# A change to a kernel

A Trainium2 kernel in Tile. Each change is traced through the code before it is run; then its result is given, and at the end why.

## The inputs

From the reference program:

~~~python
D_MODEL = 1024
BATCH = 1
SEQ = 512
DEPTH = 2
GRID_W = 64
CTX_LEN = 256
N_MIXERS = 3
Q_BLOCK = 128
ROPE_BASE = 10000.0
NORM_EPS = 1e-6
DIFF_DH = 64
DIFF_HEADS = D_MODEL // (2 * DIFF_DH)
GQA_DH = 128
GQA_HEADS = D_MODEL // GQA_DH
GQA_KV_HEADS = max(GQA_HEADS // 4, 1)
GQA_GROUP = GQA_HEADS // GQA_KV_HEADS
GLA_HEADS = 4
GLA_DK = D_MODEL // 2
GLA_DV = D_MODEL
GLA_DK_H = GLA_DK // GLA_HEADS
GLA_DV_H = GLA_DV // GLA_HEADS
GLA_GATE_RANK = 16
GLA_TAU = 16.0
GLA_CHUNK = 64
FFN_HIDDEN = ((8 * D_MODEL // 3 + 255) // 256) * 256
N_A = len(range(0, DEPTH, N_MIXERS))
N_B = len(range(1, DEPTH, N_MIXERS))
N_C = len(range(2, DEPTH, N_MIXERS))
kernel_name = 'hybrid_diff_gqa_gla_prefix_dit'
~~~

The reference program's inputs, by name, type and shape:

~~~text
x: float32 [1, 512, 1024]
c: float32 [1, 1024]
ctx: float32 [1, 256, 1024]
c_ctx: float32 [1024]
ada_w: float32 [2, 1024, 6144]
ada_b: float32 [2, 6144]
norm1_g: float32 [2, 1024]
norm2_g: float32 [2, 1024]
ffn_w_gu: float32 [2, 1024, 5632]
ffn_w_down: float32 [2, 2816, 1024]
diff_w_in: float32 [1, 1024, 3072]
diff_w_out: float32 [1, 1024, 1024]
diff_q_norm: float32 [1, 64]
diff_k_norm: float32 [1, 64]
diff_lambda_q1: float32 [1, 64]
diff_lambda_k1: float32 [1, 64]
diff_lambda_q2: float32 [1, 64]
diff_lambda_k2: float32 [1, 64]
diff_subln: float32 [1, 128]
gqa_w_in: float32 [1, 1024, 1536]
gqa_w_out: float32 [1, 1024, 1024]
gqa_q_norm: float32 [1, 128]
gqa_k_norm: float32 [1, 128]
gla_w_in: float32 [0, 1024, 3072]
gla_gate_w1_fwd: float32 [0, 1024, 16]
gla_gate_w2_fwd: float32 [0, 16, 512]
gla_gate_b_fwd: float32 [0, 512]
gla_gate_w1_bwd: float32 [0, 1024, 16]
gla_gate_w2_bwd: float32 [0, 16, 512]
gla_gate_b_bwd: float32 [0, 512]
gla_out_norm: float32 [0, 256]
gla_w_out: float32 [0, 1024, 1024]
~~~

## The kernel

This version passes the check below. Parts that the changes do not touch are left out, as marked.

~~~python
import math
from contextlib import ExitStack, nullcontext
import concourse.bass as bass
import concourse.tile as tile
from concourse import mybir
from concourse.masks import make_identity
from concourse._compat import with_exitstack
F32 = mybir.dt.float32
F32R = mybir.dt.float32r
I32 = mybir.dt.int32
AF = mybir.ActivationFunctionType
ALU = mybir.AluOpType
AX = mybir.AxisListType
PSUM = bass.MemoryType.PSUM
P = 128
D = 1024
KC = D // P
SEQ = 512
CTX = 256
T = SEQ + CTX
NLAT = SEQ // P
NTB = T // P
HID = 2816
NHC = HID // P
PIECE = 2
DEPTH = 2
EPS = 1e-6
GRID_W = 64
ROPE_BASE = 10000.0
DIFF_DH = 64
DIFF_HEADS = D // (2 * DIFF_DH)
GQA_DH = 128
GQA_HEADS = D // GQA_DH
GQA_KV = max(GQA_HEADS // 4, 1)
GQA_GROUP = GQA_HEADS // GQA_KV
LAMBDA_INIT = 0.8 - 0.6 * math.exp(-0.3 * 0)
# ... lines 37 to 44 left out
):
    nc = tc.nc
    V, S, G, PE = nc.vector, nc.scalar, nc.gpsimd, nc.tensor
    def dma(dst, src, pin=False):
        d = nc.sync.dma_start(dst, src)
        if pin:
            tc.keep_in_program_order(d)
    const = ctx.enter_context(tc.tile_pool(name="const", bufs=1))
    rawp = ctx.enter_context(tc.tile_pool(name="rawp", bufs=3))
    small = ctx.enter_context(tc.tile_pool(name="small", bufs=3))
    adap = ctx.enter_context(tc.tile_pool(name="adap", bufs=2))
    psum = {
        name: ctx.enter_context(tc.tile_pool(name=f"ps{name}", bufs=2, space=PSUM, reuse_waits="tile"))
        for name in "SPT"
    }
    def raw_tile(name, k, n):
        t = rawp.tile([P, 2048], F32, tag="raw", name=name)
        return t[:, : k * n].rearrange("p (k n) -> p k n", k=k)
    def ps2(name):
        return psum["S"].tile([P, 2, 512], F32, tag="psS", name=name)
    def psb(name, pool="P"):
        return psum[pool].tile([P, 512], F32, tag=f"ps{pool}", name=name)
    pools = {}
    def slab(tag, dt, name, k=1):
        pool, bufs = pools[tag]
        t = pool.tile([P, 2048], dt, tag=tag, name=name, bufs=bufs)
        return t if k == 1 else t.rearrange("p (k n) -> p k n", k=k)
    def split(hi, lo, src, parts=1):
        S.copy(hi, src)
        n = src.shape[-1] // parts
        for i in range(parts):
            ns = slice(i * n, i * n + n)
            if len(src.shape) == 2:
                G.tensor_sub(lo[:, ns], src[:, ns], hi[:, ns])
            else:
                G.tensor_sub(lo[:, :, ns], src[:, :, ns], hi[:, :, ns])
    def split_psum(hi, lo, src):
        S.copy(hi, src)
        V.tensor_sub(lo, src, hi)
    def mm3(ps, lhi, llo, rhi, rlo, start, stop):
        PE.matmul(ps, lhi, rhi, start=start, stop=False)
        PE.matmul(ps, lhi, rlo, start=False, stop=False)
        PE.matmul(ps, llo, rhi, start=False, stop=stop)
    def rsqrt_newton(r, m):
        V.tensor_mul(m, m, r)
        V.scalar_tensor_tensor(m, m, -0.5, r, op0=ALU.mult, op1=ALU.mult)
        V.scalar_tensor_tensor(r, m, 1.5, r, op0=ALU.add, op1=ALU.mult)
    def rstd_start(ss, n, width, name):
        m = small.tile([P, width], F32, tag=f"m{width}", name=f"m_{name}")
        r = small.tile([P, width], F32, tag=f"r{width}", name=f"r_{name}")
        V.tensor_scalar(m, ss, 1.0 / n, EPS, op0=ALU.mult, op1=ALU.add)
        S.activation(r, m, AF.Ln)
        S.activation(r, r, AF.Exp, scale=-0.5)
        return m, r
    def rstd_act(ss, n, width, name):
        m, r = rstd_start(ss, n, width, name)
        rsqrt_newton(r, m)
        return r
    def x_src(tb):
        return x_in[0, tb * P : (tb + 1) * P, :] if tb < NLAT else ctx_in[0, (tb - NLAT) * P : (tb - NLAT + 1) * P, :]
    class Part:
        def __init__(self, tiles, c0=0, n=None):
            self.tiles, self.cols, self.per = tiles, slice(c0, None if n is None else c0 + n), KC // len(tiles)
        def k(self, k, cols=None):
            return self.tiles[k // self.per][:, k % self.per, cols or self.cols]
        def q(self, q):
            k0 = 4 * q % self.per
            return self.tiles[4 * q // self.per][:, k0 : k0 + 4, self.cols]
    class Act:
        def __init__(self, pfx, lat, cx=None):
            self.t = {}
            self.t[0] = [Part([slab(t, F32R, f"{pfx}lat{h}{q}", 4) for q, t in enumerate(ts)]) for h, ts in zip("hl", lat)]
            if cx:
                self.t[1] = [Part([slab(t, F32R, f"{pfx}ctx{h}", KC)]) for h, t in zip("hl", cx)]
        def blk(self, tb):
            s, o = (0, tb) if tb < NLAT else (1, tb - NLAT)
            return [Part(t.tiles, o * P, P) for t in self.t[s]]
    h0_es = ExitStack()
    h0p = h0_es.enter_context(tc.tile_pool(name="h0p", bufs=2, side="right", reuse_waits="tile"))
    class Act0(Act):
        def __init__(self, pfx):
            self.t = {0: [], 1: []}
            for x in "hl":
                t = h0p.tile([P, KC * T], F32R, tag="h", name=f"{pfx}{x}")
                lat_ = t[:, : KC * SEQ].rearrange("p (k n) -> p k n", k=KC)
                self.t[0].append(Part([lat_[:, :4], lat_[:, 4:]]))
                self.t[1].append(Part([t[:, KC * SEQ :].rearrange("p (k n) -> p k n", k=KC)]))
    h0 = Act0("h0")
    apw_es = ExitStack()
    apw = apw_es.enter_context(tc.tile_pool(name="apw", bufs=1, side="right", reuse_waits="tile"))
    ape_es = ExitStack()
    ap_e = ape_es.enter_context(tc.tile_pool(name="ape", bufs=1, reuse_waits="tile"))
    ap_v = ape_es.enter_context(tc.tile_pool(name="apv", bufs=1, reuse_waits="tile"))
    es = ExitStack()
    npool = es.enter_context(tc.tile_pool(name="np0", bufs=2, reuse_waits="tile"))
    tb_order = [4, 5, 0, 1, 2, 3]
    xt0 = {tb: npool.tile([P, D], F32, tag="xt", name=f"xt{tb}") for tb in tb_order[:2]}
    R_C, R_CC, R_SUB = 0, 8, 16
    rows_c = npool.tile([P, P], F32, tag="rowsc", name="rows_c", bufs=1)
# ... lines 144 to 146 left out
    for tb in tb_order[:2]:
        dma(xt0[tb], x_src(tb))
    ident = const.tile([P, P], F32, name="ident")
    make_identity(nc, ident)
    identr = const.tile([P, P], F32R, name="identr")
    V.tensor_copy(identr, ident)
    ones_m = const.tile([P, P], F32, name="ones_m")
    V.memset(ones_m, 1.0 / P)
    selcol = const.tile([P, 2], F32, name="selcol")
    V.reduce_sum(selcol, ident.rearrange("p (j s) -> p s j", j=4)[:, 0:2, :], axis=AX.X)
    R_N1, R_N2, R_B = 0, 16, 32
    colsc = const.tile([P, 17], F32, name="colsc")
# ... lines 159 to 161 left out
    cols = const.tile([P, P], F32, name="cols")
    cond = const.tile([P, KC, 32], F32, name="cond")
# ... lines 164 to 170 left out
    sub_col = const.tile([P, 1], F32, name="sub_col")
    V.tensor_scalar(sub_col, colsc[:, R_SUB : R_SUB + 1], 1.0 - LAMBDA_INIT, None, op0=ALU.mult)
    mod = [const.tile([P, 48, 2], F32, name=f"mod{l}") for l in range(DEPTH)]
    modA = const.tile([P, DEPTH, 2, KC, 2], F32, name="modA")
    def gate_load(which):
        g = slab("gate", F32, f"gate0{which}", 2)
        for s in range(2):
            dma(g[:, s, :], grow0[which, s].partition_broadcast(P))
        gates[0, which] = g
    def ada_gate(j):
        ev = ada_mm(0, j, "P")
        row = adap.tile([P, 512], F32, tag="adaev", name=f"adarow0_{j}")
        dma(row[0:2, :], ada_b[0, j * 512 : j * 512 + 512].partition_broadcast(2))
        ps = psb(f"ps_adag0_{j}")
        PE.matmul(ps[0:2, :], selcol, ev, start=True, stop=True)
        V.tensor_add(row[0:2, :], row[0:2, :], ps[0:2, :])
        dma(grow0[j // 6, :, (j % 2) * 512 : (j % 2) * 512 + 512], row[0:2, :])
    def ada_steps(l, j, cs, pool, tag, accs):
        accs += [pool.tile([P, 512], F32, tag=tag, name=f"adacc{l}_{j}_{s}") for s in cs]
# ... lines 190 to 200 left out
    def ada_acc(*args):
        accs = []
        for _ in ada_steps(*args, accs):
            pass
        return accs
    def ada_cols(l, j, accs):
        n = len(accs)
        ps = psb(f"ps_adac{l}_{j}")
        for i in range(4):
            for x, acc in enumerate(accs):
                PE.matmul(ps[:, i * n + x : i * n + x + 1], acc[:, i * P : (i + 1) * P], ones_m[:, 0:1], start=True, stop=True)
        b0 = R_B + l * 48 + 4 * j
        V.scalar_tensor_tensor(
            mod[l][:, 4 * j : 4 * j + 4, :n], ps[:, : 4 * n].rearrange("p (i s) -> p i s", i=4), float(P),
            cols[:, b0 : b0 + 4].unsqueeze(2).to_broadcast([P, 4, n]), op0=ALU.mult, op1=ALU.add)
        if j in (3, 9):
            ada_scale(l, j // 6, ns=n)
    def ada_row(l, j, dst, acc):
        row = adap.tile([P, 512], F32, tag="adaev", name=f"adarow{l}_{j}")
        dma(row[0:1, :], ada_b[l : l + 1, j * 512 : j * 512 + 512])
        ps = psb(f"ps_adar{l}_{j}")
        PE.matmul(ps[0:1, :], ones_m[:, 0:1], acc, start=True, stop=True)
        V.scalar_tensor_tensor(row[0:1, :], ps[0:1, :], float(P), row[0:1, :], op0=ALU.mult, op1=ALU.add)
        dma(dst, row[0:1, :])
    def ada_mm(l, j, bank, wp=()):
        ps = psb(f"ps_ada{l}_{j}", bank)
        for half in range(2):
            if half in wp:
                w = npool.tile([P, 4, 512], F32, tag="aw", name=f"adaw{l}_{j}_{half}", bufs=4)
# ... lines 230 to 237 left out
        ev = adap.tile([P, 512], F32, tag="adaev", name=f"adaev{l}_{j}")
        (S.copy if bank == "P" else V.tensor_copy)(ev, ps)
        return ev
    def ada_chunk(l, j, ev=None, bank="P", wp=()):
        if ev is None:
            ev = ada_mm(l, j, bank, wp)
        pt = psb(f"ps_adat{l}_{j}", bank)
        for i in range(4):
            PE.transpose(pt[:, i * P : (i + 1) * P], ev[:, i * P : (i + 1) * P], ident)
        m = mod[l][:, 4 * j : 4 * j + 4, :]
        V.reduce_sum(
            m, pt.rearrange("p (i g s) -> p i s g", i=4, g=4)[:, :, 0:2, :], axis=AX.X)
        V.tensor_add(m, m, cols[:, R_B + l * 48 + 4 * j : R_B + l * 48 + 4 * j + 4].unsqueeze(2).to_broadcast([P, 4, 2]))
    def ada_scale(l, which, k0=0, nk=KC, ns=2):
        a = modA[:, l, which, k0 : k0 + nk, :ns]
        sc = mod[l][:, 24 * which + 8 + k0 : 24 * which + 8 + k0 + nk, :ns]
        r0 = (R_N1, R_N2)[which] + l * KC + k0
        V.scalar_tensor_tensor(
            a, sc, 1.0, cols[:, r0 : r0 + nk].unsqueeze(2).to_broadcast([P, nk, ns]),
            op0=ALU.add, op1=ALU.mult)
    def norm_a(xs, xt, tb, l, which):
        nm = f"{l}{which}{tb}"
        ss = small.tile([P, 1], F32, tag="ss", name=f"ss{nm}")
        S.activation(xs, xt, AF.Square, accum_out=ss)
        r = rstd_act(ss, D, 1, f"n{nm}")
        V.tensor_scalar(xs, xt, r, None, op0=ALU.mult)
        return xs
    def norm_t(xs, tb, l, which, banks=None):
        pts = []
        for q in range(2):
            nm = f"pt{l}{which}{tb}{q}"
            if banks:
                pt = psb(nm, banks)
            else:
                pt = psb(nm, "T") if q or l + which == 2 else ps2(nm)[:, 0, :]
            pts.append(pt.rearrange("p (k n) -> p k n", n=P))
            for k in range(4):
                PE.transpose(pts[q][:, k, :], xs[:, (4 * q + k) * P : (4 * q + k + 1) * P], ident)
        return pts
    last_v, last_s, last_m = [None], [None], [None]
    def norm_mod(xs, src, tb, l, which, nv=4):
        s = 0 if tb < NLAT else 1
        ht = xs.rearrange("p (k n) -> p k n", n=P)
# ... lines 281 to 290 left out
        return ht
    def norm_m(xs, src, tb, l, which, hi, lo, nv=4):
        ht = norm_mod(xs, src, tb, l, which, nv)
        for q in range(2):
            qs = slice(q * 4, q * 4 + 4)
            last_s[0] = S.copy(hi.q(q), ht[:, qs, :])
            last_v[0] = (V if q else G).tensor_sub(lo.q(q), ht[:, qs, :], hi.q(q))
    def norm_b(xs, tb, l, which, hi, lo, banks=None):
        norm_m(xs, norm_t(xs, tb, l, which, banks), tb, l, which, hi, lo)
    class Forms:
        def __init__(self, l, halves, tiles):
            self.l, self.halves, self.tiles, self.ht, self.late = l, halves, tiles, {}, []
        def put(self, name, j, src, eng):
            if name not in self.tiles:
                self.late.append((name, j, src, eng))
                return
            t, cs = self.tiles[name], slice(j * P, j * P + P)
            S.copy(t[:, 0, :, cs], src)
            last_v[0] = eng.tensor_sub(t[:, 1, :, cs], src, t[:, 0, :, cs])
        def rest(self, tiles):
            self.tiles.update(tiles)
            for a in sorted(self.late, key=lambda a: a[0]):
                self.put(*a)
        def done(self, xs, tb, banks=None):
            ht = norm_mod(xs, norm_t(xs, tb, self.l, 1, banks), tb, self.l, 1)
            half = 0 if tb in self.halves[0] else 1
# ... lines 317 to 333 left out
    def o_weights(wt, tags, w_dram, nm, ch):
        for kp in range(2):
            w = raw_tile(f"wo{nm}{ch}{kp}", 4, 512)
            dma(w, w_dram[kp * 512 : kp * 512 + 512, ch * 512 : ch * 512 + 512].rearrange("(k p) n -> p k n", p=P))
            hi, lo = [slab(tags[ch][kp], F32R, f"wo{x}{nm}{ch}{kp}", 4) for x in "hl"]
            for ks in (slice(0, 2), slice(2, 4)):
                split(hi[:, ks, :], lo[:, ks, :], w[:, ks, :], 2)
            wt[ch, kp] = (hi, lo)
    def o_acc(wt, act, ch, tb, ks, nm):
        ah, al = act.blk(tb)
        ps = psb(f"pso{nm}{ch}{tb}")
        for k in ks:
            hi, lo = wt[ch, k // 4]
            mm3(ps, ah.k(k), al.k(k), hi[:, k % 4, :], lo[:, k % 4, :], k == ks[0], k == ks[-1])
        return ps
    def out_proj(wt, tags, xt, act, tbs, w_dram, g, nm, after, part):
        for ch in range(2):
            if (ch, 0) not in wt:
                o_weights(wt, tags, w_dram, nm, ch)
            for tb in tbs if ch else [t for t in tbs if t not in part] + list(part):
# ... lines 354 to 357 left out
                tmp = xtp.tile([P, 512], F32, tag="xtmp", name=f"xo{nm}{ch}{tb}")
# ... lines 359 to 366 left out
    def ffn(l, xt, act, tbs, g, tags, mid, before, extra, after):
# ... lines 368 to 371 left out
        def down(pi, acts, wd, tbs=tbs):
            for tb in tbs:
                s = 0 if tb < NLAT else 1
                ts_ = slice(tb * P, (tb + 1) * P)
                for ch in range(2):
# ... lines 377 to 381 left out
                    tmp = xtp.tile([P, 512], F32, tag="xtmp", name=f"xd{l}_{pi}_{tb}_{ch}")
# ... lines 383 to 390 left out
        def ada_job():
            if job:
                with tc.issue_after(last[0].ins):
                    job[0][1](job[1])
                job.clear()
            if extra:
                job.append(extra.pop(0))
                with tc.issue_after(last_v[0].ins):
                    job.append(job[0][0]())
        wraw = {}
        def load(hc):
            if hc < NHC:
                w = wraw[hc] = raw_tile(f"gu{l}_{hc}", KC, 256)
                for u in range(2):
                    c0 = u * HID + hc * P
                    dma(w[:, :, u * P : u * P + P], w_gu[l, :, c0 : c0 + P].rearrange("(k p) n -> p k n", p=P))
                if hc % PIECE == 0:
                    wraw[hc, "d"] = raw_tile(f"wd{l}_{hc}", PIECE, D)
                    dma(wraw[hc, "d"], w_down[l, hc * P : (hc + PIECE) * P, :].rearrange("(k p) n -> p k n", p=P))
        st = {}
        def stage(hc):
            nm = f"{l}_{hc}"
            load(hc + 1)
            whi, wlo = [slab(tags["gu"][hc % 2], F32R, f"gu{x}{nm}", KC) for x in "hl"]
            split(whi, wlo, wraw[hc])
            return whi, wlo, ps2(f"psgu{nm}"), psb(f"psgc{nm}", "T") if ncx else None
        def gu_mm(hc, u, segs):
            whi, wlo, plat, pcx = st[hc]
            us = slice(u * P, u * P + P)
            for k in range(KC):
                for w_, x_ in ((whi, 0), (whi, 1), (wlo, 0)):
                    for kind, sl_ in segs:
                        o = pcx[:, u * CTX : u * CTX + CTX] if kind else plat[:, u, sl_]
                        last[0] = PE.matmul(
                            o, w_[:, k, us], act.t[kind][x_].k(k, sl_),
                            start=(k == 0 and x_ == 0 and w_ is whi), stop=(k == KC - 1 and w_ is wlo))
        def early(hc, segs):
            for c_ in segs:
# ... lines 429 to 440 left out
        load(0)
        for pi, piece in enumerate(pieces):
            for ci, hc in enumerate(piece):
                if hc not in st:
                    st[hc] = stage(hc)
# ... lines 446 to 449 left out
                elif hc > 1 or ncx:
                    for u in range(2):
                        gu_mm(hc, u, sum(segs, []) + [(0, slice(0, SEQ))])
                        if u == 0 and hc > 2:
                            ada_job()
                else:
# ... lines 456 to 458 left out
                def cx(u):
                    return pcx[:, u * CTX : u * CTX + CTX]
# ... lines 461 to 476 left out
                S.copy(acts[0][ci], sl)
                if hc == NHC - 1 and l + 1 < DEPTH:
                    tc.keep_in_program_order(S.preload_act_table_set("natural_log_exp_and_others"))
                last_v[0] = V.tensor_sub(acts[1][ci], sl, acts[0][ci])
                with tc.issue_after(last_s[0].ins) if pi == 1 else nullcontext():
                    split(wd[0][:, ci, :], wd[1][:, ci, :], wr[:, ci, :])
                if pending is not None:
                    if before is not None:
                        before()
                        before = None
                    cut = len(tbs) - (2 if pi == len(pieces) - 1 else 0)
                    if ci == 0:
                        down(*pending, tbs[:cut])
                    elif cut < len(tbs):
                        down(*pending, tbs[cut:])
            pending = (pi, acts, wd)
        down(*pending)
    RHS = {1: "b11", 2: "b21", 3: "b22", 4: "t4", 5: "t1", 6: "t2", 7: "t3"}
    PLEAD = 7
    def product_order():
        o = [(0, 1), None, (0, 2), (1, 1), (1, 2), None, (2, 1), (2, 2), (0, 5), (0, 6), (0, 3), (0, 7), (1, 5), (0, 4), (1, 6), (1, 3), (1, 7)]
        o += [(1, 4), (2, 5), (2, 6), (2, 3), (2, 7)]
        for h in range(3, NHC):
            o += [(h, 1), (h - 1, 4), (h, 2), (h, 5), (h, 6), (h, 3), (h, 7)]
        return o + [(NHC - 1, 4)]
    def ffn_up(l, F, ev_tile, st_tile, a_dram, adds, mid, step):
        th = len(F.halves[0]) * P
        order = product_order()
        raw, wq, wform, ev, psA, psC = {}, [], {}, {}, {}, {}
        def load(hc):
            if hc < NHC and hc not in raw:
                w = raw[hc] = raw_tile(f"gu{l}_{hc}", KC, 256)
                for u in range(2):
                    c0 = u * HID + hc * P
                    dma(w[:, :, u * P : u * P + P], w_gu[l, :, c0 : c0 + P].rearrange("(k p) n -> p k n", p=P))
# ... lines 512 to 531 left out
        def put(hc, half, src):
            dma(a_dram[hc, :, half, :], src)
        preps = [e for e in order if e]
        nprep, puts = 0, []
        for hc in range(3):
            load(hc)
        for i, e in enumerate(order):
            if e is None:
                mid()
                continue
            hc, n = e
            while nprep <= min(i + PLEAD, len(preps) - 1):
                prep(*preps[nprep])
                nprep += 1
            while puts and puts[0][0] <= i - 2:
                put(*puts.pop(0)[1:])
            if n == 1:
# ... lines 549 to 554 left out
            for k in range(4):
                for a_, b_ in ((0, 0), (0, 1), (1, 0)):
                    last_m[0] = PE.matmul(
                        ps, w[:, a_, k, :], x[:, b_, k, :],
                        start=(n in (1, 2, 5) and k == 0 and a_ + b_ == 0),
                        stop=(k == 3 and a_ == 1), skip_group_check=n in (3, 4, 6, 7))
            for e_ in {1: (0,), 2: (3,), 5: (2,), 6: (1,), 3: (4,), 7: (5,), 4: ()}[n]:
                ev[hc, e_] = ev_tile(hc, e_)
# ... lines 563 to 587 left out
    def ffn_down(l, xt, halves, g, a_dram, a_tile, banks, lo_eng, after):
        th = len(halves[0]) * P
        seq = [(half, k) for half in range(2) for k in range(NHC)]
        raws, aw, ww = {}, {}, {}
        def load(i):
            if i >= len(seq):
                return
            half, k = seq[i]
            if k % 4 == 0:
                n = min(4, NHC - k)
                r = raws["a", half, k] = raw_tile(f"ar{l}_{half}_{k}", 4, th)[:, :n]
                dma(r, a_dram[k : k + n, :, half, :].rearrange("k p n -> p k n"))
            if k % 2 == 0:
                r = raws["w", half, k] = raw_tile(f"wd{l}_{half}_{k}", 2, D)
                dma(r, w_down[l, k * P : (k + 2) * P, :].rearrange("(k p) n -> p k n", p=P))
        def prep(i):
            if i >= len(seq):
                return
            half, k = seq[i]
            if k % 4 == 0:
# ... lines 608 to 612 left out
                for e in range(n):
                    aw[half, k + e] = (t[:, 0, e], t[:, 1, e])
            r = raws["w", half, k - k % 2][:, k % 2]
            t = slab("w", F32R, f"wd{l}_{half}_{k}x", 2)
# ... lines 617 to 619 left out
        PREP, LOAD, TAIL = 3, 5, 2
# ... lines 621 to 624 left out
        for half, tbs in enumerate(halves):
            ps = {}
            for j, tb in enumerate(tbs):
                b = banks[half][j]
                if b == "S":
# ... lines 630 to 633 left out
            def mms(k, tb, ch):
                j = tbs.index(tb)
                ts_, cs = slice(j * P, j * P + P), slice(ch * 512, ch * 512 + 512)
                a, w = aw[half, k], ww[half, k]
                mm3(ps[tb][ch], a[0][:, ts_], a[1][:, ts_], w[0][:, cs], w[1][:, cs], k == 0, k == NHC - 1)
            for k in range(NHC - TAIL):
# ... lines 640 to 647 left out
            for tb in tbs:
                for ch in range(2):
                    for k in range(NHC - TAIL, NHC):
                        mms(k, tb, ch)
                    s = 0 if tb < NLAT else 1
                    cs = slice(ch * 512, ch * 512 + 512)
                    tmp = xtp.tile([P, 512], F32, tag="xtmp", name=f"xd{l}_{tb}_{ch}")
                    V.tensor_mul(tmp, ps[tb][ch], gates[g][:, s, cs])
                    last_v[0] = V.tensor_add(xt[tb][:, cs], xt[tb][:, cs], tmp)
                    after(tb, ch)
            prep(half * NHC + NHC - 1 + PREP)
    wtile = {}
    WBUF = 7
    def d_load(h):
        for kh in range(2):
            w = raw_tile(f"dw{h}_{kh}", 4, 384)
            for i in range(3):
                dma(
                    w[:, :, i * P : (i + 1) * P],
                    dw_in[0, kh * 512 : kh * 512 + 512, i * D + h * P : i * D + h * P + P].rearrange("(k p) n -> p k n", p=P))
            wtile[h, "raw", kh] = w
    def d_split(h, kq):
        w = wtile[h, "raw", kq // 2][:, 2 * (kq % 2) : 2 * (kq % 2) + 2, :]
        hi = apw.tile([P, 2, 384], F32R, tag="dwh", name=f"dwh{h}_{kq}", bufs=WBUF)
        lo = apw.tile([P, 2, 384], F32R, tag="dwl", name=f"dwl{h}_{kq}", bufs=WBUF)
        S.copy(hi, w)
        for k in range(2):
            (V if h == 1 or h == 0 and k == 0 else G).tensor_sub(lo[:, k, :], w[:, k, :], hi[:, k, :])
        wtile[h, kq] = (hi, lo)
    ctab = ap_e.tile([P, 2, NTB, DIFF_DH], F32, name="ctab")
    stab = ap_e.tile([P, 2, NLAT, DIFF_DH], F32, name="stab")
    g64 = npool.tile([P, 2, DIFF_DH], F32, tag="g64", name="g64", bufs=1)
    def load_rows():
        rows = npool.tile([P, P], F32, tag="rowsn", name="rows_n", bufs=1)
        dma(rows[0:16, :], norm1_g.rearrange("l (k p) -> (l k) p", p=P))
        dma(rows[16:32, :], norm2_g.rearrange("l (k p) -> (l k) p", p=P))
        dma(rows[32:128, :], ada_b.rearrange("l (k p) -> (l k) p", p=P))
        ps = psb("ps_rows", "T")
        PE.transpose(ps[:, :P], rows, ident)
        V.tensor_copy(cols, ps[:, :P])
    lam = const.tile([P, 1], F32, name="lam")
    def load_lam():
        lamv = npool.tile([P, 4, DIFF_DH], F32, tag="lamv", name="lamv", bufs=1)
        for i, v in enumerate((lq1, lk1, lq2, lk2)):
            dma(lamv[:, i, :], v[0].partition_broadcast(P), True)
        lprod = npool.tile([P, 2, DIFF_DH], F32, tag="lprod", name="lprod", bufs=1)
        lsum = small.tile([P, 2], F32, tag="lsum", name="lsum", bufs=1)
        V.tensor_mul(lprod, lamv[:, 0::2, :], lamv[:, 1::2, :])
        V.reduce_sum(lsum, lprod, axis=AX.X)
        S.activation(lsum, lsum, AF.Exp)
        V.tensor_sub(lam, lsum[:, 0:1], lsum[:, 1:2])
        V.tensor_scalar(lam, lam, LAMBDA_INIT, None, op0=ALU.add)
    def rope_tabs():
        rt = raw_tile("rope64t", 2, NLAT * DIFF_DH).rearrange("p c (t d) -> p c t d", d=DIFF_DH)
        dma(rt, rope64, True)
        for i, v in enumerate((dq_norm, dk_norm)):
            dma(g64[:, i, :], v[0].partition_broadcast(P), True)
        G.tensor_scalar(g64[:, 0, :], g64[:, 0, :], DIFF_DH ** -0.5, None, op0=ALU.mult)
        for i in range(2):
            gb = g64[:, i, :].unsqueeze(1)
            G.tensor_mul(ctab[:, i, :NLAT, :], rt[:, 0], gb.to_broadcast([P, NLAT, DIFF_DH]))
            G.tensor_copy(ctab[:, i, NLAT:, :], gb.to_broadcast([P, NTB - NLAT, DIFF_DH]))
            for hf in range(2):
                d_ = stab[:, i].rearrange("p t (a h q) -> p t a h q", a=2, h=2)
                s_ = rt[:, 1].rearrange("p t (a h q) -> p t a h q", a=2, h=2)
                g_ = g64[:, i, :].rearrange("p (a h q) -> p a h q", a=2, h=2)
                G.tensor_mul(
                    d_[:, :, :, hf, :], s_[:, :, :, hf, :],
                    g_[:, :, 1 - hf, :].unsqueeze(1).to_broadcast([P, NLAT, 2, DIFF_DH // 4]))
    def prep(tb):
        xs = norm_a(npool.tile([P, D], F32, tag="xs", name=f"xs{tb}"), xt0[tb], tb, 0, 0)
        pt = norm_t(xs, tb, 0, 0)
        xk = xt0[tb].rearrange("p (q k n) -> p q k n", q=2, n=P)
        V.tensor_copy(xk[:, 0], pt[0])
        S.copy(xk[:, 1], pt[1])
    for tb in tb_order[:2]:
        prep(tb)
    def norm_q(tb, q):
        s = 0 if tb < NLAT else 1
        xk = xt0[tb].rearrange("p (k n) -> p k n", n=P)
        hi, lo = h0.blk(tb)
        qs = slice(4 * q, 4 * q + 4)
        for k in range(4 * q, 4 * q + 4):
            V.tensor_scalar(
                xk[:, k, :], xk[:, k, :], modA[:, 0, 0, k, s : s + 1], mod[0][:, k, s : s + 1],
                op0=ALU.mult, op1=ALU.add)
        S.copy(hi.q(q), xk[:, qs, :])
        G.tensor_sub(lo.q(q), xk[:, qs, :], hi.q(q))
    ev0 = ada_mm(0, 0, "T", (0, 1))
    load_rows()
    ada_chunk(0, 0, ev=ev0, bank="T")
    d_load(0)
    ada_chunk(0, 2, wp=(0, 1), bank="T")
    ada_scale(0, 0, 0, 4)
    for kq in range(4):
        d_split(0, kq)
    for tb in tb_order[:2]:
        norm_q(tb, 0)
    ada_chunk(0, 1, wp=(1,), bank="T")
    ada_chunk(0, 3, wp=(0, 1), bank="T")
    ada_scale(0, 0, 4, 4)
    for tb in tb_order[:2]:
        norm_q(tb, 1)
    for n_, tbs_ in (("x3", (3,)), ("x2", (2,)), ("x01", (0, 1))):
        x2 = raw_tile(n_, len(tbs_), D)
        for e, tb in enumerate(tbs_):
            xt0[tb] = x2[:, e, :]
    for tb in tb_order[2:]:
        dma(xt0[tb], x_src(tb), True)
    rope_tabs()
    load_lam()
    for tb in tb_order[2:]:
        hi, lo = h0.blk(tb)
        if tb % 2 == 0:
            xsl = npool.tile([P, 2, D], F32, tag="aw", name=f"xs{tb}", bufs=4)
        xs = xsl[:, tb % 2, :]
        norm_b(norm_a(xs, xt0[tb], tb, 0, 0), tb, 0, 0, hi, lo)
    es.close()
    dram = ctx.enter_context(tc.tile_pool(name="dram", bufs=1, space=bass.MemoryType.DRAM))
    NSPILL = DIFF_HEADS - 2
    o_spill = [dram.tile([P, T], F32, name=f"ospill{h}") for h in range(NSPILL)]
    es = ExitStack()
    ap = es.enter_context(tc.tile_pool(name="ap", bufs=1, reuse_waits="tile"))
    gates = {}
    grow0 = dram.tile([2, 2, D], F32, name="grow0")
    grow = dram.tile([2, D], F32, name="grow")
    def ada0(j):
        ada_chunk(0, j)
        if j == 9:
            ada_scale(0, 1)
    def mk_ada1(j):
        acc = lambda: ada_acc(1, j, (0, 1) if j < 4 else (0,), adap, "adaev")
        if j // 2 % 3 == 2:
            dst = grow[j // 6 : j // 6 + 1, (j % 2) * 512 : (j % 2) * 512 + 512]
            return acc, lambda accs: ada_row(1, j, dst, accs[0])
        return acc, lambda accs: ada_cols(1, j, accs)
    NB = NTB
    ktile, qtile, vtile, dst, pst, ot = {}, {}, {}, {}, {}, {}
    def d_proj(h, bi):
        tb = tb_order[bi]
        ah, al = h0.blk(tb)
        ps = psb(f"psp{h}_{tb}", "P")
# ... lines 790 to 792 left out
        qk = ap_e.tile([P, 4, DIFF_DH], F32, tag="qk", name=f"qk{h}_{tb}", bufs=2)
        vh = ap_v.tile([P, P], F32R, tag="vh", name=f"vh{h}_{tb}", bufs=18)
        vl = ap_v.tile([P, P], F32R, tag="vl", name=f"vl{h}_{tb}", bufs=18)
# ... lines 796 to 799 left out
    def d_norm(h, bi):
        tb = tb_order[bi]
        qk = dst[h, bi]
        t1 = ap_e.tile([P, 4, DIFF_DH], F32, tag="t1", name=f"t1_{h}_{tb}", bufs=3)
        ss = small.tile([P, 4], F32, tag="ss4", name=f"ss4_{h}_{tb}")
        S.activation(t1, qk, AF.Square)
        V.reduce_sum(ss, t1, axis=AX.X)
        m_, r = rstd_start(ss, DIFF_DH, 4, f"qk{h}_{tb}")
        dst[h, bi] = (qk, t1, m_, r)
    def d_rope(h, bi):
        tb = tb_order[bi]
        qk, t1, m_, r = dst[h, bi]
        rsqrt_newton(r, m_)
        G.tensor_mul(qk, qk, r.unsqueeze(2).to_broadcast([P, 4, DIFF_DH]))
        for i in range(2):
            gs = slice(2 * i, 2 * i + 2)
            G.tensor_mul(t1[:, gs], qk[:, gs], ctab[:, i, tb].unsqueeze(1).to_broadcast([P, 2, DIFF_DH]))
        if tb < NLAT:
            t2 = ap_e.tile([P, 4, DIFF_DH], F32, tag="t2", name=f"t2_{h}_{tb}")
            v5 = lambda t: t.rearrange("p g (a h q) -> p g a h q", a=2, h=2)
            for i in range(2):
                gs = slice(2 * i, 2 * i + 2)
                st = stab[:, i, tb].rearrange("p (a h q) -> p a h q", a=2, h=2)
                for hf in range(2):
                    G.tensor_mul(
                        v5(t2)[:, gs, :, hf, :], v5(qk)[:, gs, :, 1 - hf, :],
                        st[:, :, hf, :].unsqueeze(1).to_broadcast([P, 2, 2, DIFF_DH // 4]))
            G.tensor_add(t1, t1, t2)
        dst[h, bi] = t1
    def d_dup(h, bi):
        tb = tb_order[bi]
        t1 = dst[h, bi]
        khl = ap_e.tile([P, 2, 2, DIFF_DH], F32R, tag="khl", name=f"khl{h}_{tb}", bufs=2)
        qd = ap_e.tile([P, 2, 2, DIFF_DH], F32, tag="qd", name=f"qd{h}_{tb}", bufs=2)
        S.copy(khl[:, :, 0, :], t1[:, 2:4])
        G.tensor_sub(khl[:, :, 1, :], t1[:, 2:4], khl[:, :, 0, :])
        S.copy(qd, t1[:, 0:2].unsqueeze(2).to_broadcast([P, 2, 2, DIFF_DH]))
        dst[h, bi] = (khl, qd)
    def d_tr(h, bi):
        tb = tb_order[bi]
# ... lines 840 to 846 left out
        if (h, s) not in ktile:
            ktile[h, s] = ap.tile([P, 2, (SEQ, CTX)[s]], F32R, tag=f"kst{s}", name=f"kst{h}_{s}", bufs=2)
        S.copy(ktile[h, s][:, :, o * P : (o + 1) * P], pk[:, :256].rearrange("p (m n) -> p m n", m=2))
        qh = ap_e.tile([P, 2, P], F32R, tag="qh", name=f"qh{h}_{tb}", bufs=7)
        ql = ap_e.tile([P, 2, P], F32R, tag="ql", name=f"ql{h}_{tb}", bufs=7)
        split_psum(qh, ql, pk[:, 256:].rearrange("p (m n) -> p m n", m=2))
        qtile[h, tb] = (qh, ql)
    def a_s(h, bi):
        tb = tb_order[bi]
        qh, ql = qtile.pop((h, tb))
        ps2 = []
        if tb < NLAT:
            for m_ in range(2):
                ps = psum["S"].tile([P, 2, 512], F32, tag="psS", name=f"pS{h}_{tb}_{m_}")
                for s in range(2):
                    o = ps[:, 0, :] if s == 0 else ps[:, 1, :CTX]
                    PE.matmul(o, qh[:, m_, :], ktile[h, s][:, m_, :], start=True, stop=False)
                    PE.matmul(o, ql[:, m_, :], ktile[h, s][:, m_, :], start=False, stop=True)
                ps2.append(ps.rearrange("p a n -> p (a n)")[:, :T])
        else:
            ps = psum["S"].tile([P, 2, 512], F32, tag="psS", name=f"pS{h}_{tb}")
            for m_ in range(2):
                PE.matmul(ps[:, m_, :CTX], qh[:, m_, :], ktile[h, 1][:, m_, :], start=True, stop=False)
                PE.matmul(ps[:, m_, :CTX], ql[:, m_, :], ktile[h, 1][:, m_, :], start=False, stop=True)
                ps2.append(ps[:, m_, :CTX])
        pst[h, bi] = ps2
    def a_exp(h, bi):
        tb = tb_order[bi]
        p = [ap.tile([P, T], F32, tag=f"p{i}", name=f"p{h}_{tb}_{i}", bufs=3 - i) for i in range(2)]
        pst[h, bi] = softmax_exp(p, pst[h, bi], T if tb < NLAT else CTX, f"{h}_{tb}")
    def a_comb(h, bi):
        nk = T if tb_order[bi] < NLAT else CTX
        p, l_ = pst[h, bi]
        nm = f"{h}_{bi}"
        rl = small.tile([P, 2], F32, tag="rl2", name=f"rl{nm}")
        V.reciprocal(rl, l_)
        (G if h >= 6 else V).tensor_scalar(p[1][:, :nk], p[1][:, :nk], rl[:, 1:2], lam, op0=ALU.mult, op1=ALU.mult)
        V.scalar_tensor_tensor(
            p[0][:, :nk], p[0][:, :nk], rl[:, 0:1], p[1][:, :nk], op0=ALU.mult, op1=ALU.subtract)
        pst[h, bi] = p[0]
    def kbs_of(bi):
        return list(range(NTB)) if tb_order[bi] < NLAT else list(range(NLAT, NTB))
    def a_tr(h, bi):
        a = pst.pop((h, bi))
        kbs = kbs_of(bi)
        if bi % 2 == 0:
            pst[h, "aT"] = [
                ap.tile([P, NTB, 2 * P], F32R, tag=f"aT{x}", name=f"aT{x}{h}_{bi}") for x in "hl"]
        hi, lo = pst[h, "aT"]
        qs = slice((bi % 2) * P, (bi % 2) * P + P)
        return transpose_probs(a, len(kbs), hi[:, :, qs], lo[:, :, qs], f"{h}_{bi}")
    def a_pv(h, bi):
        hi, lo = pst.pop((h, "aT"))
        kbs = kbs_of(bi)
        po = psb(f"po{h}_{bi}", "T")
        for i, kb in enumerate(kbs):
            vh, vl = vtile[h, kb]
            mm3(po[:, :256], vh, vl, hi[:, i, :], lo[:, i, :], i == 0, i == len(kbs) - 1)
        if bi == 1:
            ot[h] = ap.tile([P, T], F32, tag="o", name=f"o{h}", bufs=2)
        t0 = tb_order[bi - 1] * P
        S.copy(ot[h][:, t0 : t0 + 256], po[:, :256])
    def o_stat(h):
        o = ot[h]
        sq = ap.tile([P, T], F32, tag="sq", name=f"sq{h}")
        S.activation(sq, o, AF.Square)
        ot[h, "n"] = sq
    def o_mean(h):
        sq = ot[h, "n"]
        pm = psum["S"].tile([P, 2, 512], F32, tag="psS", name=f"pm{h}")
        for hf in range(2):
            PE.matmul(pm[:, hf, :384], ones_m, sq[:, hf * 384 : hf * 384 + 384], start=True, stop=True)
        mt = ap.tile([P, T], F32, tag="mt", name=f"mt{h}")
        V.tensor_scalar(mt.rearrange("p (a n) -> p a n", a=2), pm[:, :, :384], EPS, -0.5, op0=ALU.add, op1=ALU.mult)
        ot[h, "n"] = (sq, mt)
    def o_norm1(h):
        sq, mt = ot[h, "n"]
        S.activation(sq, mt, AF.Ln, scale=-2.0)
        S.activation(sq, sq, AF.Exp, scale=-0.5)
    def o_norm2(h):
        sq, mt = ot[h, "n"]
        (G if h >= 5 else V).tensor_mul(mt, mt, sq)
        (G if h >= 5 else V).tensor_mul(mt, mt, sq)
    def o_norm3(h):
        o = ot.pop(h)
        sq, mt = ot.pop((h, "n"))
        V.scalar_tensor_tensor(sq, mt, 1.5, sq, op0=ALU.add, op1=ALU.mult)
        V.scalar_tensor_tensor(o, o, sub_col, sq, op0=ALU.mult, op1=ALU.mult)
        if h < NSPILL:
            dma(o_spill[h], o)
        else:
            for s, sl in ((0, slice(0, SEQ)), (1, slice(SEQ, T))):
                hi, lo = oT.t[s]
                split(hi.k(h), lo.k(h), o[:, sl])
    def softmax_exp(p, ps2, n, nm):
        w = len(ps2)
        mx = small.tile([P, w], F32, tag=f"mx{w}", name=f"mx{nm}")
        l_ = small.tile([P, w], F32, tag=f"l{w}", name=f"l{nm}")
        for i, s in enumerate(ps2):
            V.tensor_reduce(mx[:, i : i + 1], s, axis=AX.X, op=ALU.max, negate=True)
            S.activation(p[i][:, :n], s, AF.Exp, bias=mx[:, i : i + 1], accum_out=l_[:, i : i + 1])
        return p, l_
    def transpose_probs(a, nk, hi, lo, nm, banks="TT"):
        todo = []
        for g0 in range(0, nk, 3):
            g = range(g0, min(g0 + 3, nk))
            pt = psb(f"pat{nm}_{g0}", banks[g0 // 3]).rearrange("p (k n) -> p k n", n=P)
            for i in g:
                PE.transpose(pt[:, i - g0, :], a[:, i * P : (i + 1) * P], ident)
            S.copy(hi[:, g0 : g0 + len(g), :], pt[:, : len(g), :])
            todo.append((lo[:, g0 : g0 + len(g), :], pt[:, : len(g), :], hi[:, g0 : g0 + len(g), :]))
        return todo
    def finish_lo(todo):
        for lo, src, hi in todo:
            V.tensor_sub(lo, src, hi)
    oT = None
    NSLOT = DIFF_HEADS * NB
    LEAD = NB + 1
    if True:
        for n in range(-LEAD, NSLOT + NB + 3):
            m = n + LEAD
            h, bi = divmod(n, NB)
            hm, bm = divmod(m, NB)
            live = 0 <= n < NSLOT
            if bm == 0 and hm + 1 < DIFF_HEADS:
                d_load(hm + 1)
            if live:
                a_s(h, bi)
            if 0 <= m - 2 < NSLOT:
                d_dup(*divmod(m - 2, NB))
            if 0 <= m - 1 < NSLOT:
                d_norm(*divmod(m - 1, NB))
            if live:
                a_exp(h, bi)
            if 0 <= n - 1 < NSLOT:
                a_comb(*divmod(n - 1, NB))
            if 0 <= m - 1 < NSLOT:
                d_rope(*divmod(m - 1, NB))
            if 0 <= n - 3 < NSLOT and n % 2 == 0:
                a_pv(*divmod(n - 3, NB))
            if 0 <= n - 2 < NSLOT:
                finish_lo(a_tr(*divmod(n - 2, NB)))
            if bi == 3 and 1 <= h <= DIFF_HEADS:
                o_stat(h - 1)
            for b_, f_ in ((0, o_norm1), (1, o_norm2), (2, o_norm3)):
                if bi == b_ and 2 <= h <= DIFF_HEADS + 1:
                    f_(h - 2)
            if bm in (0, 1, 2) and hm + 1 < DIFF_HEADS and n < NSLOT:
                d_split(hm + 1, bm)
            if m < NSLOT:
                d_proj(hm, bm)
            if bi == 5 and 1 <= h <= DIFF_HEADS:
                o_mean(h - 1)
            if bm == 5 and hm + 1 < DIFF_HEADS and n < NSLOT:
                d_split(hm + 1, 3)
            if 0 <= m - 2 < NSLOT:
                d_tr(*divmod(m - 2, NB))
# ... lines 1004 to 1007 left out
    s2 = s2_es.enter_context(tc.tile_pool(name="s2", bufs=1, side="right", reuse_waits="tile"))
    pools.update(w=(s2, 4))
    def half_slab(name, dt=F32):
        return s2.tile([P, 1024], dt, tag="fa", name=name, bufs=2)
# ... lines 1012 to 1019 left out
    for h0_ in range(0, NSPILL, 2):
        w = raw_tile(f"ol{h0_}", 2, T)
        for h in (h0_, h0_ + 1):
            dma(w[:, h - h0_, :], o_spill[h])
# ... lines 1024 to 1027 left out
    NPAC = 4
    part = {}
    pac = [half_slab(f"pac{i}").rearrange("p (k n) -> p k n", k=2) for i in range(NPAC // 2)]
    for i, tb in enumerate(tb_order[:NPAC]):
        ps = o_acc(wt, oT, 0, tb, range(NSPILL), "0p")
        part[tb] = pac[i // 2][:, i % 2, :]
        S.copy(part[tb], ps)
    xtp = ctx.enter_context(tc.tile_pool(name="xtp", bufs=2, reuse_waits="tile"))
    s3 = ctx.enter_context(tc.tile_pool(name="s3", bufs=1, reuse_waits="tile"))
    pools.update(gate=(s3, 1), x=(s3, 2), xc=(s3, 1))
    up_es, m_es = ExitStack(), ExitStack()
    bfp = up_es.enter_context(tc.tile_pool(name="bfp", bufs=1, reuse_waits="tile"))
    eva = up_es.enter_context(tc.tile_pool(name="eva", bufs=2, reuse_waits="tile"))
    mp = m_es.enter_context(tc.tile_pool(name="mp", bufs=4, reuse_waits="tile"))
    gate_load(0)
    xt = {}
    for pr in ((4, 5), (0, 1), (2, 3)):
        t = slab("xc" if pr[0] == 4 else "x", F32, f"x{pr[0]}", 2)
        for e, tb in enumerate(pr):
            xt[tb] = t[:, e, :]
            dma(xt[tb], x_src(tb))
    def mk_after(l, which, xslot, finish, lag, hold=None):
        nq = []
        def after(tb, flush=False):
            if tb is not None:
                nq.append((tb, norm_a(xslot(tb), xt[tb], tb, l, which)))
            while len(nq) > (0 if flush else lag) and (flush or tb != hold):
                b, xs = nq.pop(0)
                finish(xs, b)
                if flush == 1 and flush is not True:
                    break
        return after
    def slots(tags, nm, ring=False):
        free = []
        def slot(tb):
            while tags and (ring or not free):
                t = slab(tags.pop(0), F32, f"xs{nm}_{len(tags)}", 2)
                free.extend([t[:, 0, :], t[:, 1, :]])
            free.append(free.pop(0))
            return free[-1] if ring else free.pop()
        return slot
    def finish_to(l, which, act):
        return lambda xs, tb: norm_b(xs, tb, l, which, *act.blk(tb))
    HALVES = ([4, 5, 0], [1, 2, 3])
    TH = 3 * P
    form_view = lambda t: t.rearrange("p (x k n) -> p x k n", x=2, k=4)
    F0 = Forms(0, HALVES, {
        n: form_view(bfp.tile([P, 8 * TH], F32R, tag=n, name=f"hf0{n}", bufs=1)) for n in ("b11", "b21", "b22")})
    after = mk_after(0, 1, lambda tb: mp.tile([P, D], F32, tag="m", name=f"xs01{tb}") if tb not in (2, 3) else half_slab(f"xs01{tb}"), lambda xs, tb: F0.done(xs, tb, "T" if tb in (2, 3) else None), 1, NLAT - 1)
    out_proj(wt, wtags, xt, oT, tb_order, dw_out[0], gates[0, 0], "0", after, part)
    tt = [h0p.tile([P, KC * T], F32R, tag="h", name=f"tf{i}") for i in range(2)]
    F0.rest({n: form_view(tt[i // 2][:, i % 2 * 8 * TH : i % 2 * 8 * TH + 8 * TH]) for i, n in enumerate(("t1", "t2", "t3", "t4"))})
    lat = list(range(NLAT))
    def ada_work(js):
        for j in js:
            cs = (0, 1) if j < 4 else (0,)
            accs = [adap.tile([P, 512], F32, tag="adaev", name=f"adacc1_{j}_{s}") for s in cs]
# ... lines 1085 to 1104 left out
    def ada_step(i):
        while ada_n[0] < (i - 14) // 2:
            ada_n[0] += 1
            next(ada_it, None)
    a0 = dram.tile([NHC, P, 2, TH], F32, name="a0")
    def mid0():
        after(None, 1)
        if not evb:
            evb.append(None)
            return
        evb.clear()
        m_es.close()
        gate_load(1)
        evb.append(up_es.enter_context(tc.tile_pool(name="evb", bufs=2, reuse_waits="tile")))
    evb = []
    st0 = eva.tile([P, 2, 4, P], F32, tag="st", name="st0", bufs=1)
    def ev0(hc, e):
        n = ("c1", "c2", "c5", "g1", "g2", "u2")[e]
        return (eva if e in (0, 3) else evb[0]).tile([P, TH], F32, tag=n, name=f"{n}0_{hc}", bufs=3 if n == "g1" else 2)
    ffn_up(
        0, F0, ev0, lambda hc: st0[:, hc % 2], a0, (G, G, G, G), mid0, ada_step)
    for _ in ada_it:
        pass
    up_es.close()
    a2t = h0p.tile([P, KC * T], F32R, tag="h", name="a2t")
    s3b = ctx.enter_context(tc.tile_pool(name="s3b", bufs=1, reuse_waits="tile"))
    pools.update(l=(s3b, 4), k=(s3b, 2), g=(s3b, 2))
    h1 = Act("h1", ("ll", "ll"), "kk")
    after = mk_after(
        1, 0, slots(["g", "g"], "10", True),
        lambda xs, tb: norm_b(xs, tb, 1, 0, *h1.blk(tb), banks="P" if tb in HALVES[0] else None), 1)
    ffn_down(
        0, xt, HALVES, (0, 1), a0, lambda i: a2t[:, i % 2 * 8 * TH : i % 2 * 8 * TH + 8 * TH],
# ... lines 1138 to 1141 left out
    cde = ctx.enter_context(tc.tile_pool(name="cde", bufs=1, side="right", reuse_waits="tile"))
    pools.update({t_: (cde, 2) for t_ in "cde"})
    s2b = ctx.enter_context(tc.tile_pool(name="s2b", bufs=1, side="right", reuse_waits="tile"))
# ... lines 1145 to 1149 left out
    if True:
        def norm_rope(ps, nh, tb, i, nm, also=None):
            if not temps:
                t_ = raw_tile("gtemp", 1, 2048)[:, 0, :]
                temps.extend(t_[:, i * 512 : i * 512 + 512].rearrange("p (h d) -> p h d", h=4) for i in range(4))
            q, t1 = [t[:, :nh, :] for t in temps[:2]]
            temps[:] = temps[2:] + temps[:2]
            ss = small.tile([P, nh], F32, tag=f"gss{nh}", name=f"gss{nm}")
# ... lines 1158 to 1163 left out
            if tb < NLAT:
                t2 = xtp.tile([P, 512], F32, tag="xtmp", name=f"gu{nm}").rearrange("p (h d) -> p h d", h=4)[:, :nh, :]
# ... lines 1166 to 1182 left out
        def g_weights(c0, nm, tags):
            wt = []
            for kh in range(2):
                w = raw_tile(f"gw{nm}{kh}", 4, 512)
                dma(w, gw_in[0, kh * 512 : kh * 512 + 512, c0 : c0 + 512].rearrange("(k p) n -> p k n", p=P))
                hi, lo = [slab(tags[kh], F32R, f"gw{x}{nm}{kh}", 4) for x in "hl"]
                for k in range(4):
                    split(hi[:, k, :], lo[:, k, :], w[:, k, :])
                    wt.append((hi[:, k, :], lo[:, k, :]))
            return wt
        def g_proj(wt, tb, nm):
            ah, al = h1.blk(tb)
            ps = psb(f"psg{nm}{tb}", "P")
            for k in range(KC):
                hi, lo = wt[k]
                mm3(ps, ah.k(k), al.k(k), hi, lo, k == 0, k == KC - 1)
            return ps
        def tr(t_, nh, dsts, nm):
            pt = psb(f"pt{nm}", "T")
            for h in range(nh):
                PE.transpose(pt[:, h * P : (h + 1) * P], t_[:, h, :], ident)
            split_psum(dsts[0], dsts[1], pt[:, : nh * P].rearrange("p (h n) -> p h n", n=P))
        pend = None
        wt = g_weights(GQA_HEADS * GQA_DH, "kv", "ed")
        gct, gst = [t.rearrange("p (i t d) -> p i t d", i=2, t=NLAT) for t in (lambda t: (t[:, :1024], t[:, 1024:]))(slab("gate", F32, "gtab"))]
        rt = raw_tile("rope128", 1, 2048)[:, 0, :]
        g128 = rt[:, 1024:1280].rearrange("p (i d) -> p i d", i=2)
        rt = rt[:, :1024].rearrange("p (c t d) -> p c t d", c=2, t=NLAT)
        dma(rt, rope128)
        for i, v in enumerate((gq_norm, gk_norm)):
            dma(g128[:, i, :], v[0].partition_broadcast(P))
        V.tensor_scalar(g128[:, 0, :], g128[:, 0, :], GQA_DH ** -0.5, None, op0=ALU.mult)
# ... lines 1215 to 1224 left out
        def g_step(pc, tb, pend):
                ps = g_proj(wt, tb, pc)
                if pend is not None:
                    tr(*pend)
                ts_ = slice(tb * P, (tb + 1) * P)
                if pc == "kv":
                    k_ = norm_rope(ps[:, :256], GQA_KV, tb, 1, f"k{tb}", (vv[0][:, tb, :], vv[1][:, tb, :], ps[:, 256:512]))
                    return (k_, GQA_KV, [t[:, :, ts_] for t in kT], f"k{tb}")
                else:
                    q_ = norm_rope(ps, 4, tb, 0, f"q{pc}{tb}")
                    return (q_, 4, [t[:, :, ts_] for t in qT[pc]], f"q{pc}{tb}")
        for tb in tb_order:
# ... lines 1237 to 1248 left out
    LAG = 2
    NU = GQA_HEADS * NLAT
    if True:
        gst_, pends = {}, []
        tr_at = {2: 0, 3: 1, 5: 2, 7: 3}
        for n in range(NU + LAG):
# ... lines 1255 to 1259 left out
            if n < NU:
                kv = h // GQA_GROUP
                ts_ = slice(tb * P, (tb + 1) * P)
                ps = psum["S"].tile([P, 2, 512], F32, tag="psS", name=f"pgS{h}_{tb}")
# ... lines 1264 to 1276 left out
            if n < NU:
                rl = small.tile([P, 1], F32, tag="rl1", name=f"rlg{n}")
# ... lines 1279 to 1283 left out
                po = psb(f"pgo{n}", "P")
# ... lines 1285 to 1295 left out
    after = mk_after(1, 1, slots(["f", "xc"], "11", True), finish_to(1, 1, h3), 1, NLAT - 1)
    out_proj(wto, wtags, xt, oT1, lat, gw_out[0], gates[1, 0], "1", after, {})
    tags1 = dict(gu="gk", a=None, al="l", sil="l")
    def store(tb, ch):
        last = tb == NLAT - 1
        if ch or last:
            cs = slice(ch * 512 if last else 0, ch * 512 + 512)
            dma(out[0, tb * P : (tb + 1) * P, cs], xt[tb][:, cs])
    ffn(1, xt, h3, lat, (1, 1), tags1, lambda: after(None, True), None, [], store)
def _rope_tables(head_dim):
# ... lines 1306 to 1308 left out
    col = np.tile(np.arange(GRID_W), rows)
# ... lines 1310 to 1316 left out
    sign = np.tile(np.repeat([-1.0, 1.0], head_dim // 4), 2)
    tab = np.stack([np.cos(ang), np.sin(ang) * sign]).astype(np.float32)
    return np.ascontiguousarray(tab.reshape(2, NLAT, P, head_dim).transpose(2, 0, 1, 3))
_INS = [
# ... lines 1321 to 1324 left out
def kernel(**inputs):
# ... lines 1326 to 1332 left out
    for name, a in vals:
        arrays[f"in_{name}_dram"] = a
        args.append(nc.dram_tensor(f"in_{name}_dram", a.shape, mybir.dt.from_np(a.dtype), kind="ExternalInput").ap())
    args.append(nc.dram_tensor("out_0_dram", (1, SEQ, D), F32, kind="ExternalOutput").ap())
# ... lines 1337 to 1341 left out
~~~

## The check

Each version is built for the chip and then run in the instruction-level simulator with its race detector on. The run must end, and the outputs must be finite and agree with the reference within bounds. A version can fail by a data race, a semaphore race, a deadlock, NaN or inf, wrong values, a read of memory that it has not written, or a refusal by the build. The simulator fills memory that was never written with NaN and refuses most reads of bytes that still belong to an earlier tile. Tile gives a tile its slot at its first write; tiles of one tag take their slots in the order in which the code first writes them, while other ready work may be reordered; a deadlock over slots is found when the kernel is built.

## Change 1, to the kernel above

~~~diff
--- before.py
+++ after.py
@@ -698,7 +698,7 @@
         V.tensor_sub(lam, lsum[:, 0:1], lsum[:, 1:2])
         V.tensor_scalar(lam, lam, LAMBDA_INIT, None, op0=ALU.add)
     def rope_tabs():
-        rt = raw_tile("rope64t", 2, NLAT * DIFF_DH).rearrange("p c (t d) -> p c t d", d=DIFF_DH)
+        rt = npool.tile([P, 2, NLAT, DIFF_DH], F32, tag="rt", name="rope64t", bufs=1)
         dma(rt, rope64, True)
         for i, v in enumerate((dq_norm, dk_norm)):
             dma(g64[:, i, :], v[0].partition_broadcast(P), True)
@@ -748,14 +748,12 @@
     ada_scale(0, 0, 4, 4)
     for tb in tb_order[:2]:
         norm_q(tb, 1)
-    for n_, tbs_ in (("x3", (3,)), ("x2", (2,)), ("x01", (0, 1))):
-        x2 = raw_tile(n_, len(tbs_), D)
-        for e, tb in enumerate(tbs_):
-            xt0[tb] = x2[:, e, :]
     for tb in tb_order[2:]:
+        xt0[tb] = npool.tile([P, D], F32, tag="xl", name=f"xl{tb}", bufs=4)
         dma(xt0[tb], x_src(tb), True)
     rope_tabs()
     load_lam()
+    d_load(1)
     for tb in tb_order[2:]:
         hi, lo = h0.blk(tb)
         if tb % 2 == 0:
@@ -968,7 +966,7 @@
             h, bi = divmod(n, NB)
             hm, bm = divmod(m, NB)
             live = 0 <= n < NSLOT
-            if bm == 0 and hm + 1 < DIFF_HEADS:
+            if bm == 0 and 1 < hm + 1 < DIFF_HEADS:
                 d_load(hm + 1)
             if live:
                 a_s(h, bi)
~~~

### Trace

1. The diff, hunk by hunk.
 - `rope_tabs`: `rt` leaves the rotating `raw` tag (3 slots) for a new `npool` tag `rt`, `[P, 2, 4, 64]` F32, one slot.
 - Block inputs: raw tiles `x3`, `x2`, `x01` go. `xt0[0..3]` become four `npool` tiles of tag `xl`, `[P, 1024]` F32, `bufs=4`.
 - `d_load(1)` is added after `load_lam()`, writing raw tiles `dw1_0` and `dw1_1`.
 - Main loop: `if bm == 0 and 1 < hm + 1 < DIFF_HEADS` skips the load for head 1.

2. `rt`: is its shape still right? The old view was p, c=2, t=4, d=64 after the rearrange. The new tile has those four dimensions directly. `dma(rt, rope64, True)` writes all of it before `rt[:, 0]` and `rt[:, 1].rearrange("p t (a h q) -> ...")` read it. Names and bytes agree.

3. `xl`: `dma(xt0[tb], x_src(tb), True)` fills `[P, 1024]` for tb 0, 1, 2, 3. `norm_a(xs, xt0[tb], ...)` reads the same extent. Four tiles have four slots, so none waits on another. The writers precede the readers.

4. `d_load(1)`: does head 1 get loaded once, and before its split? The loop starts at n=-7, m=0, hm=0, bm=0. The new test is 1 < 1, false, so the skipped load is the one made earlier. `d_split(1, 0)` at m=0 reads `wtile[1, "raw", 0]`, set by the early call. At m=6, hm=1, the test 1 < 2 holds and `d_load(2)` runs. The last is hm=6, giving 7 < 8, which loads head 7. Keys are complete.

5. Can the raw ring block? `dw0_0` and `dw0_1` are read by `d_split(0, kq)`, already issued before the new load. The `wp=(1,)` call to `ada_mm` probably sends its half 0 to raw, but its lines are partly left out. Then come `dw1_0` and `dw1_1`, each `[P, 2048]`. Their releasing splits for kq 0 to 2 come at m=0, 1, 2, and kq 3 at m=5. `d_load(2)` is first written at m=6, after those in code. No later raw tile is needed to release them. Nothing printed makes a cycle.

6. Space: `npool` has grown by 4 x 4096 + 2048 = 18432 bytes per partition. `rawp` still reserves three 8192-byte slots, so nothing is given back. What is open beside `npool`?
 - `rawp`: 3 x 8192 = 24576.
 - `adap`: `adaev`, 2 x 2048 = 4096.
 - `h0p`: KC*T = 6144 elements, 24576 bytes, x 2 = 49152.
 - `apw`: `dwh` and `dwl`, 2 x 384 x 4 = 3072 each, x 7 x 2 = 43008.
 - `ap_e`: `ctab` 3072, `stab` 2048, `qk` 2048, `t1` 3072, `t2` 1024, `khl` 2048, `qd` 2048, `qh` and `ql` 7168 each = 29696.
 - `ap_v`: `vh` and `vl`, 18 x 512 x 2 = 18432.
 Sum: 168960, without `const` and `small`.

7. `npool` before the change: `xt` 8192, `rowsc` 512, `rowsn` 512, `aw` 4 x 8192 = 32768, `g64` 512, `lamv` 1024, `lprod` 512, `xs` 8192 = 52224. Total then: 221184. With the new tags `npool` is 70656 and the total 239616, still without `const` and `small`.

8. Which limit applies? The Trainium skill's SBUF page gives 224 KiB active per partition on trn2, 229376 bytes, and about 208 KiB (212992) after DMA scratch. The old 221184 is above 212992, yet that version passes. Therefore this build does not withhold all of that scratch, or the count is too high somewhere. The main phase tests the count: `ap` holds `kst` 12288, `p0`/`p1` 15360, `aT` 12288, `o` 6144, `sq` and `mt` 6144 = 52224, exactly the old `npool`. It sits beside the same pools, so 221184 is reached there too, leaving at most 8192 for `const` and `small`. Of the two figures, only the active size is consistent with the count.

9. Could the new total still fit? 239616 exceeds 229376 by 10240, before `const` (at least `ident`, `identr`, `ones_m`, `cols` at 512 each, `cond` at 1024). Left-out lines can only add tiles. Could `ap_e` or `apw` be absent while `npool` is open? Both are entered before it, and `ape_es` and `apw_es` are not closed before `es.close()`. `d_split(0, kq)`, `ctab` and `stab` are written during it. The full reservation of `vh` and `qh` rests on a pool holding `bufs` slots per tag, which the stacked pools imply.

10. Weighing: the data flow and ring order of the new code close cleanly. The fault is capacity: 18432 bytes added where at most 8192 were free, past even the physical partition size. It is met while the kernel is built, ahead of any run. The forecast is a refusal for lack of SBUF space.

Verdict before the run: the build refuses it (chance of passing: 6 in 100).

### Result

The version was refused by the build.

~~~text
ValueError: Not enough space for pool "np0" with 69 kb per partition, max_allocated=0 in MemoryType.SB. There was 52.125 kb per partition left
  Pool allocated at kernel.py:139
  line 1336, in kernel: tile_backbone(tc, *args)
~~~

## Trying a fix

Steps 6, 7 and 10 found this. Pool "np0" is `npool`: its 70656 bytes are the message's 69 kb, against 52.125 kb left. The old 51 kb leaves 1.125 kb, so neither the 16 KiB of `xl` nor the 2 KiB `rt` may reserve new bytes.

~~~diff
--- before.py
+++ after.py
@@ -699,5 +699,5 @@
         V.tensor_scalar(lam, lam, LAMBDA_INIT, None, op0=ALU.add)
     def rope_tabs():
-        rt = npool.tile([P, 2, NLAT, DIFF_DH], F32, tag="rt", name="rope64t", bufs=1)
+        rt = npool.tile([P, D], F32, tag="xt", name="rope64t")[:, : 2 * NLAT * DIFF_DH].rearrange("p (c t d) -> p c t d", c=2, t=NLAT)
         dma(rt, rope64, True)
         for i, v in enumerate((dq_norm, dk_norm)):
@@ -750,5 +750,7 @@
         norm_q(tb, 1)
     for tb in tb_order[2:]:
-        xt0[tb] = npool.tile([P, D], F32, tag="xl", name=f"xl{tb}", bufs=4)
+        if tb % 2 == 0:
+            xl = npool.tile([P, 2, D], F32, tag="aw", name=f"xl{tb}", bufs=4)
+        xt0[tb] = xl[:, tb % 2, :]
         dma(xt0[tb], x_src(tb), True)
     rope_tabs()
~~~

`npool` returns to 51 kb. Two input pairs and the two `xs` pairs fill exactly the four `aw` slots, after the weights whose matmuls come earlier. `rope64t` takes an `xt` slot after `norm_q` has finished with block 4 or 5. Neither wait depends on later work, and `d_load(1)` keeps the raw ring to itself. The remaining risk is an order over slots or DMAs that left-out lines impose; it looks small. Chance of passing: 88 in 100.

The patched version passed the check.

The patch cures the capacity fault; it was not run on a chip. The run confirms that the borrowed slots and the early `d_load(1)` work together, but tests no hunk alone. Inputs lose slots of their own: they wait for earlier `aw` weights, and `rope64t` for an `xt` slot. The matmuls that release those weights are in lines left out, so that part of the try rests on the run. "`d_load(1)` keeps the raw ring to itself" is false: `d_load(0)` used that ring before it, and `d_load(2)` follows.

## Why change 1 failed

A pool reserves the slots of all its tags at once, when it is placed; the message's size for `np0` equals that sum. Before the change, the inputs of blocks 0 to 3 and the rope table lay in `raw` slots that `rawp` had already reserved. Moving them out returned nothing, since `rawp` keeps its three slots. In the patched version they use slots that `npool` already holds, so its reservation does not grow.

On a chip. The build refuses this version, so no program exists and nothing reaches a chip.

The trace in hindsight. The forecast was right, and by the true cause. Steps 6 and 7 decided it, and steps 8 and 9 set the sum against the limit. Step 8's bound of 8192 bytes before `const` and `small` holds; the spare room after all the other pools was 1152. The result settles one doubt: the counted pools beside `np0` (168960) plus the 53376 left make 222336, above 212992, so the build does not stop at 208 KiB. If the limit is 229376, `const`, `small` and anything uncounted take 7040. Step 5's remark that `ada_mm` "probably sends its half 0 to raw" rested on lines left out. Its conclusion that the raw ring with the added `d_load(1)` does not block is borne out by the patched version, which leaves the sequence of raw tiles as the change had it.

To carry over. When a change moves tiles from a shared rotating tag to new tags of another pool, add slots times bytes for every tag of the receiving pool and compare with what the pools open beside it leave. The old pool shrinks only if one of its tags goes away, or if a tag's `bufs` or largest tile shrinks.
